# A change to a kernel

A Trainium2 kernel in Tile. Each change is traced through the code before it is run; then its result is given, and at the end why.

## The inputs

From the reference program:

~~~python
D_MODEL = 1024
BATCH = 1
SEQ = 256
DEPTH = 2
CHUNK = 64
HEAD_DIM = 64
N_MIX_HEADS = D_MODEL // HEAD_DIM
MEM_HEADS = 4
SELF_HEADS = N_MIX_HEADS - MEM_HEADS
SWA_KV_HEADS = 3
SWA_GROUP = SELF_HEADS // SWA_KV_HEADS
WINDOW = 128
WINDOW_CHUNKS = WINDOW // CHUNK
ROT_DIM = HEAD_DIM // 4
ROT_HALF = ROT_DIM // 2
ROPE_THETA = 500000.0
FOX_BLOCK = 128
MEM_LEN = 256
D_FF = ((8 * D_MODEL // 3 + 127) // 128) * 128
N_EXPERTS = 8
TOP_K = 2
EXPERT_BLOCK = 128
LN_EPS = 1e-5
NEG = -1e30
ATTN_SCALE = HEAD_DIM ** -0.5
DN_ALPHA = (2.0 * DEPTH) ** 0.25
DN_BETA = (8.0 * DEPTH) ** -0.25
N_SWA_LAYERS = (DEPTH + 1) // 2
N_FOX_LAYERS = DEPTH // 2
SWA_IN = (SELF_HEADS + 2 * SWA_KV_HEADS + MEM_HEADS) * HEAD_DIM
FOX_IN = (3 * SELF_HEADS + MEM_HEADS) * HEAD_DIM + SELF_HEADS
N_META = 16
ROPE_THETA_2 = 10000.0
EPS = 1e-6
A_HEADS = 4
A_DK = 128
A_DV = 128
A_CONV = 4
B_HEADS = 4
B_DH = 128
IDX_HEADS = 8
IDX_DIM = 64
TOPK_MAX = 256
TOPK_DIV = 4
Q_BLOCK = 64
def setup_inputs(seed=0):
    out = dict(first_inputs(seed))
    for name, value in second_inputs(seed + 1).items():
        if name != "x":
            out[name + "_2"] = value
    return out
def setup_inputs(seed=0):
    import zlib
    import numpy as np
    out = dict(_drawn_inputs(seed))
    spreads = {}
    factors = {'attn_sinks': 8.0,
     'a_out_norm_2': 5.472,
     'q_norm_2': 8.0,
     'k_norm_2': 8.0,
     'kidx_norm_2': 4.041,
     'norm_ffn_2': 2.687}
    for name, (base, spread) in spreads.items():
        noise = np.random.default_rng([zlib.crc32(name.encode()), seed]).standard_normal(out[name].shape)
        drawn = base * np.exp(spread * noise) if base else spread * noise
        out[name] = __import__('jax').numpy.asarray(drawn.astype(out[name].dtype))
    for name, factor in factors.items():
        out[name] = (out[name] * factor).astype(out[name].dtype)
    return out
~~~

## The kernel

This version passes the check below. Parts that the changes do not touch are left out, as marked.

~~~python
import math
from contextlib import ExitStack
import numpy as np
import concourse.bass as bass
import concourse.tile as tile
from concourse import mybir
from concourse.bass import ds
F = mybir.dt.float32
R = mybir.dt.float32r
BF = mybir.dt.bfloat16
I32 = mybir.dt.int32
U32 = mybir.dt.uint32
AF = mybir.ActivationFunctionType
OP = mybir.AluOpType
AX = mybir.AxisListType
D = 1024
KB = 8
S = 256
NM = 16
T2 = S + NM
DFF = 2816
FB = DFF // 128
CH = ((0, NM), (NM, 128), (NM + 128, 128))
TWO = [(0, 128), (128, 128)]
# ... lines 25 to 29 left out
def make_consts():
    p = np.arange(128)
    cols = {}
    cols["ident"] = np.eye(128)
    cols["ones"] = np.ones((128, 128))
    cols["mean"] = np.full((128, 128), 1.0 / D)
# ... lines 36 to 46 left out
    cols["inv1"], cols["sgn1"], cols["perm1"] = inv, sgn, perm
    cols["causal"] = np.where(p[None, :] <= p[:, None], 0.0, NEG)
    cols["ustrict"] = (p[:, None] < p[None, :]) * 1.0
    cols["iota"] = np.tile(p[None, :], (128, 1)) * 1.0
    cols["ones1"] = np.ones((128, 1))
    cols["iota8"] = np.tile(np.arange(8)[None, :], (128, 1)) * 1.0
# ... lines 53 to 57 left out
    cols["fsel"] = sel
# ... lines 59 to 61 left out
    cols["half"] = a
# ... lines 63 to 66 left out
    cols["swam"] = b
    cols["uincl"] = (p[:, None] <= p[None, :]) * 1.0
# ... lines 69 to 71 left out
    cols["selhl"] = z
    rot = []
    for dim in (128, 64):
# ... lines 75 to 78 left out
        rot += [np.concatenate([c, c] * rep, 0), np.concatenate([s, -s] * rep, 0)]
    cols["rot"] = np.concatenate(rot, 1)
# ... lines 81 to 83 left out
        same = (p[:, None] // (2 * b)) == (p[None, :] // (2 * b))
# ... lines 85 to 87 left out
    cols["lev"] = np.concatenate(lev, 1)
    off, parts, n = {}, [], 0
    for k, v in cols.items():
        off[k] = (n, v.shape[1])
        n += v.shape[1]
        parts.append(v.astype(np.float32))
    return np.concatenate(parts, 1), off
# ... lines 95 to 101 left out
    def tile(self, l, k0, n, c0, c):
        key = (k0, n, c0, c)
        if key not in self.places:
            self.places[key] = self.used
            self.used += 128 * n * c
            assert self.used <= self.size
        o = self.places[key]
        l = ds(l, 1) if isinstance(l, int) else l
        return self.ap[l, o:o + 128 * n * c].rearrange("o (p x) -> (o p) x", p=128)
# ... lines 111 to 118 left out
def make_vectors(i):
    blocks = lambda a: np.asarray(a).reshape(-1, 128).T
    rows = lambda a: np.tile(np.asarray(a).reshape(1, -1), (128, 1))
    cut = lambda w: np.asarray(w).reshape(8, 128, -1).transpose(1, 0, 2).reshape(128, -1)
    low = lambda a: np.concatenate([a, np.zeros((128 - a.shape[0], a.shape[1]), np.float32)], 0)
    w2 = np.asarray(i["w_in_2"])
    cols = {k: blocks(i[k]) for k in ("ln_attn_g", "ln_attn_b", "ln_ffn_g", "ln_ffn_b", "norm_mix_2", "norm_ffn_2",
                                      "b_gate_2", "conv_a_2", "conv_ffn_2", "a_out_norm_2", "q_norm_2", "k_norm_2")}
    cols["kidx_norm_2"] = low(np.asarray(i["kidx_norm_2"]).T)
    for k in ("attn_sinks", "b_router", "dt_bias_2", "a_log_2"):
        cols[k] = rows(i[k])
    cols["b_forget"] = low(np.asarray(i["b_forget"]).T)
    cols["meta"] = cut(np.asarray(i["meta_tokens_2"]).T)
# ... lines 132 to 138 stand in the diff
        n += v.shape[1]
    return np.ascontiguousarray(np.concatenate(list(cols.values()), 1)), off
class Kern:
    def __init__(self, ctx, tc, ins, out, cst, coff, dbg=None, stop=None):
        self.ctx, self.tc, self.nc, self.i, self.out = ctx, tc, tc.nc, ins, out
        self.dbg = dbg or (lambda *a: None)
        self.stop = stop
        ep = ctx.enter_context
        self.cp = ep(tc.tile_pool(name="cst", bufs=1))
        self.ap_ = ep(tc.tile_pool(name="act", bufs=1))
        self.cst_d, self.coff = cst, coff
# ... lines 150 to 152 left out
        self.sums = {}
        self.piece = 1024, 1024
    def acc(self):
        return self.ps.tile([128, 512], F, tag="acc", name="acc", bufs=self.nps[0])
    def pt(self):
        return self.ps.tile([128, 512], F, tag="pt", name="pt", bufs=self.nps[1])
    def sc(self):
        return self.ps.tile([128, 512], F, tag="sc", name="sc", bufs=self.nps[2])
# ... lines 161 to 166 left out
    def ax(self):
        return self.ps.tile([128, 512], F, tag="ax", name="ax", bufs=1)
    def idle(self, tag):
        return self.ap_.tile([128, KB * T2], F, tag=tag, name="raw" + tag, bufs=2 if tag != "xa" else 1)[:, :2048]
    def x_a(self):
        return self.ap_.tile([128, KB, T2], F, tag="xa", name="xa", bufs=1)
    def x_b(self):
        return self.mp.tile([128, KB, S], F, tag="xb", name="xb", bufs=1)
    def pair(self, T=T2):
        h = self.ap_.tile([128, KB, T2], R, tag="xh", name="xh", bufs=2)
        l = self.ap_.tile([128, KB, T2], R, tag="xl", name="xl", bufs=2)
        return h[:, :, :T], l[:, :, :T]
    def split(self, h, l, src, scale=None):
        nc = self.nc
        nc.scalar.activation(h, src, AF.Copy)
        nc.vector.tensor_tensor(l, src, h.bitcast(F), op=OP.subtract)
# ... lines 183 to 186 left out
    def load_w(self, src, kb, c):
        nc = self.nc
        raw = self.ahead.pop(0) if self.ahead else None
        h = self.wp.tile([128, 2048], R, tag="wh", name="wh", bufs=self.nwb[1])
        l = self.wp.tile([128, 2048], R, tag="wl", name="wl", bufs=self.nwb[1])
        n = kb * c
        if raw is None:
            raw = self.fetch(src, kb, c)
        for i in range(0, n, self.piece[0]):
            o = slice(i, min(i + self.piece[0], n))
            nc.scalar.activation(h[:, o], raw[:, o], AF.Copy)
        for i in range(0, n, self.piece[1]):
            o = slice(i, min(i + self.piece[1], n))
            nc.vector.tensor_tensor(l[:, o], raw[:, o], h[:, o].bitcast(F), op=OP.subtract)
        return (h[:, :n].rearrange("p (k c) -> p k c", k=kb),
                l[:, :n].rearrange("p (k c) -> p k c", k=kb))
    def kgroups(self, nk, c):
        per = max(1, 2048 // c)
# ... lines 205 to 211 left out
    def linear(self, xs, w, c0, c, blocks, T, evac, tokmajor=(), accs=None, raws=None):
        nc = self.nc
        xh, xl = xs
        nk = xh.shape[1]
        gs = self.kgroups(nk, c)
        fb = []
        for b in blocks:
            if isinstance(b, tuple):
                o, m = b
                fb.append((m, (lambda o, m: (lambda a: a[:, ds(o, m)]))(o, m)))
            else:
                fb.append((128, b))
        units = [("f", i) for i in range(len(fb))]
        for i, (o, m, ev) in enumerate(tokmajor):
            units += [("t", i, tt) for tt in range((T + 127) // 128)]
        ps = {u: self.acc() for u in units} if len(gs) > 1 else {}
        for k0, n in gs:
            wh, wl = self.load_w(w(k0, n, c0, c), n, c)
            for u in units:
                if len(gs) == 1:
                    ps[u] = self.acc()
                for j in range(n):
                    k = k0 + j
                    st, sp = k == 0, k == nk - 1
                    if u[0] == "f":
                        m, f = fb[u[1]]
                        o = ps[u][:m, :T]
                        nc.tensor.matmul(o, f(wh[:, j]), xh[:, k], start=st, stop=False)
                        nc.tensor.matmul(o, f(wh[:, j]), xl[:, k], start=False, stop=False)
                        nc.tensor.matmul(o, f(wl[:, j]), xh[:, k], start=False, stop=sp)
                    else:
                        off, m, ev = tokmajor[u[1]]
                        t0 = u[2] * 128
                        tn = min(128, T - t0)
                        o = ps[u][:tn, :m]
                        nc.tensor.matmul(o, xh[:, k, ds(t0, tn)], wh[:, j, ds(off, m)], start=st, stop=False)
                        nc.tensor.matmul(o, xl[:, k, ds(t0, tn)], wh[:, j, ds(off, m)], start=False, stop=False)
                        nc.tensor.matmul(o, xh[:, k, ds(t0, tn)], wl[:, j, ds(off, m)], start=False, stop=sp)
                    if sp:
                        if u[0] == "f":
                            evac(u[1], o)
                        else:
                            ev(u[2], o)
    def consts(self):
# ... lines 256 to 260 left out
        self.ident = self.c["ident"]
# ... lines 262 to 265 left out
    def vectors(self):
        nc = self.nc
        self.identb = self.cp.tile([128, 128], BF, name="identb")
        nc.vector.tensor_copy(self.identb, self.ident)
        self.causb = self.cp.tile([128, 128], BF, name="causb")
        nc.vector.tensor_copy(self.causb, self.c["causal"])
        o = self.i["off"]
        n = o["meta"][0]
        vt = self.cp.tile([128, n], F, name="vec")
        nc.scalar.dma_start(vt, self.i["vec"][:, :n])
# ... lines 276 to 285 left out
        self.vn = {k: v[k] for k in ("a_out_norm_2", "q_norm_2", "k_norm_2", "kidx_norm_2")}
        self.sinks, self.brout, self.bforg = v["attn_sinks"], v["b_router"], v["b_forget"][:12]
    def late(self, pool, name):
        a, w = self.i["off"][name]
        t = pool.tile([128, w], F, name=name)
        self.nc.scalar.dma_start(t, self.i["vec"][:, ds(a, w)])
        return t.rearrange("p (k c) -> p k c", k=KB)
    def load_x(self, x, xh, xl, w):
        nc = self.nc
        raw = self.raw()
        for k in range(0, KB, 2):
            o = slice(k, k + 2)
# ... lines 298 to 302 left out
        for k in range(0, KB, 2):
            o = slice(k, k + 2)
            self.split(xh[:, o], xl[:, o], x[:, o])
# ... lines 306 to 349 left out
    def ln_mean(self, z, k, n):
        if k == 0:
            self.lm = self.sc()[:, :S]
        a = self.add_up("z", z[:, k], k) if k < n else z[:, k]
        if k >= n - 1:
            self.nc.tensor.matmul(self.lm, self.c["mean"], a, start=k == max(n - 1, 0), stop=k == KB - 1)
    def layer_norm(self, z, g, b, xh, xl, done=None):
        nc = self.nc
        q = self.pt()[:, :2]
        self.zero(q, True, False)
        for k in range(KB):
# ... lines 361 to 368 left out
        p = self.sc()[:, :S]
        for t in range(2):
            nc.tensor.matmul(p[:, ds(t * 128, 128)], y[:, t:t + 1].to_broadcast([128, 128]), self.ident,
                             start=True, stop=True)
        for k in range(KB):
# ... lines 374 to 381 left out
    def attend(self, pool, qs, ks, vs, outs, nk, extra=None, sink=None):
        nc = self.nc
        P = {}
        for t in range(2):
            n = nk[t] * 128
            pvs = [self.sc()[:, :2 * n].rearrange("p (b k) -> p b k", b=2) for _ in range(2)]
# ... lines 388 to 390 left out
            for b in range(2):
                for h in range(2):
                    sl = slice(h * 64, h * 64 + 64)
                    nc.tensor.matmul(pvs[h][:, b], qs[b][sl, ds(t * 128, 128)], ks(b, h)[:, :n],
                                     start=b == 0 and not extra, stop=b == 1, skip_group_check=True)
            for h, pv in enumerate(pvs):
# ... lines 397 to 415 left out
        for b in range(2):
            pts = []
            for h in range(2):
                p = self.pt()
                segs = {}
                c = 0
                for kt in range(2):
                    for t in range(2):
                        if kt < nk[t]:
                            nc.tensor.transpose(p[:, ds(c, 128)], P[t, h][:, b, ds(kt * 128, 128)], self.ident)
# ... lines 426 to 428 left out
                if h == 0:
                    nc.scalar.activation(pT[:, :c], p[:, :c], AF.Copy)
# ... lines 431 to 433 left out
            o = self.pt()
# ... lines 435 to 440 left out
            self.split(outs[b][0], outs[b][1], o[:, :S])
# ... lines 442 to 445 left out
    def mem_tokens(self, pool):
        raw = self.fetch(self.i["mem"], KB, S)
# ... lines 448 to 461 left out
    def residual(self, z, x, w, xs, alpha=ALPHA):
        nc = self.nc
        def ev(k, p):
            nc.vector.scalar_tensor_tensor(z[:, k], x[:, k], alpha, p, op0=OP.mult, op1=OP.add)
            self.ln_mean(z, k, 6)
# ... lines 467 to 469 left out
    def layer0(self):
        nc, I, tc = self.nc, self.i, self.tc
# ... lines 472 to 540 left out
        with tc.tile_pool(name="f0", bufs=1) as pool:
# ... lines 542 to 544 left out
            for j in range(0, FB, 4):
# ... lines 546 to 549 left out
                def ev(b, p):
                    nc.vector.tensor_tensor(sa[b], sa[b], p, op=OP.mult)
                    self.split(gh[:, j + b], gl[:, j + b], sa[b])
# ... lines 553 to 558 left out
    def layer1(self, x, xh, xl):
        nc, I, tc = self.nc, self.i, self.tc
# ... lines 561 to 638 left out
    def moe(self, x, xh, xl):
        nc, I, tc = self.nc, self.i, self.tc
        c = self.c
        with tc.tile_pool(name="moe", bufs=1) as pool:
# ... lines 643 to 646 left out
            w2 = pool.tile([128, KB, 16], R, name="wr2")
# ... lines 648 to 737 left out
    def gather(self, pool, xt, of, first=False):
# ... lines 739 to 759 left out
        for i, (_, gate) in enumerate(of):
# ... lines 761 to 765 left out
            gs = pool.tile([128, 1], F, tag="gs", name="gs", bufs=3)
# ... lines 767 to 769 left out
            nc.vector.tensor_copy(gs, p[:, 256:257])
            got.append(([a[:, :, ds(i * 128, 128)] for a in xe], ohT, gs))
        return got
    def pair_y(self, pool, dt=R):
        return pool.tile([128, 2, D], dt, tag="yp", name="yp", bufs=1)
    def in_tiles(self, wi):
        for j in range(0, FB, 4):
            w = min(4, FB - j) * 128
            for base in (0, DFF):
                for k0, n in self.kgroups(KB, w):
                    yield wi(k0, n, base + j * 128, w), n, w
    def expert_in(self, pool, xe, wi):
        nc = self.nc
        gh = pool.tile([128, FB, 128], R, tag="egh", name="egh", bufs=1)
        gl = pool.tile([128, FB, 128], R, tag="egl", name="egl", bufs=1)
        tiles = self.in_tiles(wi)
        def turn(j, nb, g):
            p = self.pt()
            for b in range(nb):
                nc.tensor.transpose(p[:, ds(b * 128, 128)], g[:, ds(b * 128, 128)], self.ident)
            self.split(gh[:, j:j + nb], gl[:, j:j + nb], p[:, :nb * 128].rearrange("p (j t) -> p j t", j=nb))
        last = None
        for j in range(0, FB, 4):
# ... lines 793 to 795 left out
            for base in (0, DFF):
                a = self.acc()[:, :w]
                ab.append(a)
                for k0, n in self.kgroups(KB, w):
                    wh, wl = self.load_w(*next(tiles))
                    for q in range(n):
                        k = k0 + q
                        nc.tensor.matmul(a, xe[0][:, k], wh[:, q], start=k == 0, stop=False)
                        nc.tensor.matmul(a, xe[1][:, k], wh[:, q], start=False, stop=False)
                        nc.tensor.matmul(a, xe[0][:, k], wl[:, q], start=False, stop=k == KB - 1)
# ... lines 806 to 813 left out
    def expert_out(self, pool, gT, got, wo, y, x=None):
        nc = self.nc
        gh, gl = gT
        xe, ohT, gs = got
        ys = [self.acc() for _ in range(2)]
        for k0 in range(0, FB, 2):
            wh, wl = self.load_w(wo(k0, 2, 0, D), 2, D)
            for q in range(2):
                k = k0 + q
                for h in range(2):
                    o = ds(h * 512, 512)
                    nc.tensor.matmul(ys[h], gh[:, k], wh[:, q, o], start=k == 0, stop=False)
                    nc.tensor.matmul(ys[h], gl[:, k], wh[:, q, o], start=False, stop=False)
                    nc.tensor.matmul(ys[h], gh[:, k], wl[:, q, o], start=False, stop=k == FB - 1)
        yp = self.pair_y(pool)
        yh, yl = yp[:, 0], yp[:, 1]
        for h in range(2):
            o = ds(h * 512, 512)
            nc.scalar.activation(yh[:, o], ys[h], AF.Copy, scale=gs)
            nc.vector.scalar_tensor_tensor(yl[:, o], ys[h], gs, yh[:, o].bitcast(F), op0=OP.mult, op1=OP.subtract)
        for b in range(0, KB, 2):
            p = self.sc()
# ... lines 836 to 844 left out
    def consts2(self, pool):
        nc, I = self.nc, self.i
# ... lines 847 to 850 left out
        self.selhl = pool.tile([128, 8], R, name="selhlr")
# ... lines 852 to 859 left out
        for t0, tn in CH:
            nc.vector.tensor_copy(self.caus3[:, ds(t0, tn)], self.causb[:, :tn])
# ... lines 862 to 869 left out
    def rsq(self, y, x, tag="rq"):
# ... lines 871 to 884 left out
    def stat(self, h, k):
        nc = self.nc
        if k == 0:
            self.st = self.sc()[:, :3]
            self.zero(self.st, True, False)
        sq = self.square(h[:, k], k, 7)
        for c, (t0, tn) in enumerate(CH) if k >= 7 - 1 else ():
            nc.tensor.matmul(self.st[:tn, c:c + 1], sq[:, ds(t0, tn)], self.c["mean"][:, :1], start=False, stop=False)
        if k == KB - 1:
# ... lines 894 to 896 left out
    def ready(self, h, k, g):
# ... lines 898 to 901 left out
        nc.scalar.activation(a, h[:, k], AF.Copy, scale=g[:, k:k + 1])
        nc.vector.scalar_tensor_tensor(b, h[:, k], g[:, k:k + 1], a.bitcast(F), op0=OP.mult, op1=OP.subtract)
        self.stat(h, k)
    def rms(self):
# ... lines 906 to 908 left out
        q = self.sc()[:, :T2]
        for c, (t0, tn) in enumerate(CH):
            nc.tensor.matmul(q[:, ds(t0, tn)], self.ry[:tn, c:c + 1].to_broadcast([tn, 128]), self.ident[:tn, :tn],
                             start=True, stop=True)
        self.rq = self.ap_.tile([128, T2], F, tag="sumz", name="rq", bufs=1)
        nc.scalar.activation(self.rq, q, AF.Copy)
    def normed(self, h, g):
        nc = self.nc
        nh, nl = self.pair()
        for k in range(KB):
            t = self.ap_.tile([128, T2], F, tag="sq", name="sq", bufs=2)
            nc.vector.tensor_tensor(t, h[:, k], self.rq, op=OP.mult)
            nc.scalar.activation(nh[:, k], t, AF.Copy, scale=g[:, k:k + 1])
            nc.vector.scalar_tensor_tensor(nl[:, k], t, g[:, k:k + 1], nh[:, k].bitcast(F),
                                           op0=OP.mult, op1=OP.subtract)
        return nh, nl
    def scaled(self, pool, evac, t0=0):
        def ev(b, p):
            t = pool.tile([128, T2], F, tag="vf", name="vf", bufs=2)[:, t0:]
            self.nc.vector.tensor_tensor(t, p, self.rq[:, t0:], op=OP.mult)
            evac(b, t)
        return ev
    def part(self, xs, t0):
        return tuple(a[:, :, t0:] for a in xs)
    def mlp(self, l, h):
        nc, I = self.nc, self.i
        t0, t1 = (NM - 2, NM) if l else (0, 0)
        self.rms()
        cw = self.convf[l]
        w = I["w_up_2"][l]
        Tg, Tn = T2 - t0, T2 - t1
        pad = t0 + 2 - t1
        with self.tc.tile_pool(name="f2", bufs=1) as pool:
            gh = pool.tile([128, FB, Tn], R, name="gh")
            gl = pool.tile([128, FB, Tn], R, name="gl")
            for j in range(0, FB, 2):
                sa = [pool.tile([128, Tn], F, tag="sa", name="sa", bufs=5) for _ in range(2)]
                def ev1(b, p):
# ... lines 947 to 949 left out
                    nc.scalar.activation(r[:, pad:], p, AF.Copy)
# ... lines 951 to 955 left out
                def ev2(b, p):
                    nc.vector.tensor_tensor(sa[b], sa[b], p, op=OP.mult)
                    self.split(gh[:, j + b], gl[:, j + b], sa[b])
                u = n if j else self.hg
                self.linear(self.part(u, t0), w, j * 128, 256, TWO, Tg, ev1 if j else self.scaled(pool, ev1, t0))
                if not j:
                    n = self.normed(h, self.v["norm_ffn_2"][:, l])
                self.linear(self.part(u, t1), w, DFF + j * 128, 256, TWO, Tn, ev2 if j else self.scaled(pool, ev2, t1))
            def ev(k, p):
                nc.vector.tensor_tensor(h[:, k, t1:], h[:, k, t1:], p, op=OP.add)
                if l:
                    nc.sync.dma_start(self.out[:, ds(k * S, S)], h[:, k, NM:])
                else:
                    self.ready(h, k, self.v["norm_mix_2"][:, 1])
            for c in range(4):
                self.linear((gh, gl), I["w_down_2"][l], c * 256, 256, TWO, Tn, lambda b, p: ev(c * 2 + b, p))
    def mixer(self, l, h):
        nc, I = self.nc, self.i
        self.rms()
        w = I["w_in_2"][l]
        t0 = NM - 2 if l else 0
        Tn = T2 - t0
        with self.tc.tile_pool(name="mx", bufs=1) as pool:
            self.mxp = pool
            n = self.normed(h, self.v["norm_mix_2"][:, l])
            qk = self.ap_.tile([128, KB, T2], F, tag="xh", name="qk", bufs=2)
            bi = self.ap_.tile([128, KB, T2], F, tag="xl", name="bi", bufs=2)
            tm = self.gates(l, self.hg, w, pool)
            Bv = pool.tile([128, 3, 4, 128], F, name="Bv")
            cw = self.convw[l]
            def conv(d, p, i):
                r = pool.tile([128, 3 + T2], F, tag="cr", name="cr", bufs=2)
                nc.gpsimd.memset(r[:, :3], 0.0)
                nc.scalar.activation(r[:, 3:], p, AF.Copy)
                nc.scalar.activation(d, p, AF.Copy, scale=cw[:, 3, i:i + 1])
# ... lines 991 to 993 left out
            def part(j0):
                for j in (j0, j0 + 2):
                    ev = lambda b, p: conv(qk[:, j + b], p, j + b)
                    first = j == 4
                    self.linear(self.hg if first else n, w, j * 128, 256, TWO, T2, self.scaled(pool, ev) if first else ev)
                return self.delta_norm(qk, j0, pool)
            def keys():
                rw = self.rows(part(4), pool, self.pt())
                for j in range(4):
                    p = self.pt()[:, :T2]
                    self.bcast(rw, j, p)
                    nc.vector.tensor_tensor(qk[:, 4 + j], qk[:, 4 + j], p, op=OP.mult)
            def queries():
                nc.vector.tensor_scalar(tm["rq"], part(0), 128.0 ** -0.5, None, op0=OP.mult)
                nc.vector.tensor_tensor(tm["rqe"], tm["rq"], tm["eg"], op=OP.mult)
            def ev(b, p, j):
                d = pool.tile([128, T2], F, tag="vf", name="vf", bufs=2)
                conv(d, p, 8 + j + b)
                self.to_tokens(d, lambda c: Bv[:CH[c][1], c, j + b], self.ax(),
                               lambda c: tm["be"][:CH[c][1], c, j + b:j + b + 1])
            def values():
                for j in range(0, 4, 2):
                    self.linear(n, w, 1024 + j * 128, 256, TWO, T2, lambda b, p: ev(b, p, j))
            keys()
            dn = self.deltanet(l, qk, Bv, tm, pool)
# ... lines 1019 to 1021 left out
            ob = pool.tile([128, KB, Tn], R, name="ob")
            self.sparse(l, n, w, bi, tm, pool, ob, t0)
# ... lines 1024 to 1026 left out
            for j in list(range(8, 16, 2)) + list(range(0, 8, 2)):
                self.linear(nt, I["w_gate_2"][l], j * 128, 256, TWO, Tn,
                            lambda b, p: nc.scalar.activation(gt[:, j + b], p, AF.Tanh, scale=0.5,
                                                              bias=self.bgh[:, l, j + b:j + b + 1]))
            oa = self.ap_.tile([128, KB, T2], R, tag="xh", name="oa", bufs=2)[:, :, :Tn]
            def ev(b, p):
                z = pool.tile([128, T2], F, tag="vf", name="vf", bufs=2)[:, t0:]
                nc.scalar.activation(z, p, AF.Tanh, scale=0.5)
                nc.vector.scalar_tensor_tensor(z, z, 1.0, p, op0=OP.add, op1=OP.mult)
                q = qk[:, b, t0:]
                nc.vector.tensor_tensor(q, q, z, op=OP.mult)
                self.split(oa[:, b], oa[:, 4 + b], q)
            for j in range(0, 4, 2):
                self.linear(nt, w, 1536 + j * 128, 256, TWO, Tn, lambda b, p: ev(j + b, p))
# ... lines 1041 to 1045 left out
            for br in (1, 0):
                for c in range(2):
                    def ev(b, p):
                        g = gt[:, br * 8 + c * 4 + b]
                        nc.vector.scalar_tensor_tensor(g, g, 1.0, p, op0=OP.add, op1=OP.mult)
                        if not br:
                            nc.vector.tensor_tensor(g, g, gt[:, 8 + c * 4 + b], op=OP.add)
                            self.split(y[0][:, c * 4 + b], y[1][:, c * 4 + b], g)
                    self.linear(ab[br], I["w_branch_b_2" if br else "w_branch_a_2"][l], c * 512, 512, four, Tn, ev)
            def ev(k, p):
                nc.vector.scalar_tensor_tensor(h[:, k, t0:], p, 0.5, h[:, k, t0:], op0=OP.mult, op1=OP.add)
                self.ready(h, k, self.v["norm_ffn_2"][:, l])
            for c in range(4):
                self.linear(y, I["w_out_2"][l], c * 256, 256, TWO, Tn, lambda b, p: ev(c * 2 + b, p))
    def to_tokens(self, src, dst, p, scale=None):
        nc = self.nc
        for c, (t0, tn) in enumerate(CH):
            nc.tensor.transpose(p[:tn, ds(c * 128, 128)], src[:, ds(t0, tn)], self.ident)
        for c, (t0, tn) in enumerate(CH):
            nc.scalar.activation(dst(c), p[:tn, ds(c * 128, 128)], AF.Copy, scale=scale(c) if scale else 1.0)
    def rows(self, src, pool, p):
        nc = self.nc
        m = src.shape[2]
        rw = pool.tile([40, T2], R, tag="rw", name="rw", bufs=1)
        nc.gpsimd.memset(rw.bitcast(F), 0.0)
        p = p[:m, :T2]
        for c, (t0, tn) in enumerate(CH):
            nc.tensor.transpose(p[:, ds(t0, tn)], src[:tn, c], self.ident[:tn, :tn])
        nc.scalar.activation(rw[:m], p, AF.Copy)
        nc.vector.tensor_tensor(rw[32:32 + m], p, rw[:m].bitcast(F), op=OP.subtract)
        return rw
    def bcast(self, rw, j, p, stop=True):
# ... lines 1078 to 1099 stand in the diff
        f = pool.tile([128, 8, 12], F, name="gf")
        x, a, s, u = (f[:, j] for j in range(4))
        v3 = lambda t: t.rearrange("p (c h) -> p c h", c=3)
        bc = lambda t: t[:, l, None, :].to_broadcast([128, 3, 4])
        nc.vector.tensor_tensor(v3(x), tk[:, :, 0:4], bc(self.dtb), op=OP.add)
        self.log1p_exp_neg_abs(a, s, u, x)
        nc.vector.scalar_tensor_tensor(s, x, 0.0, a, op0=OP.max, op1=OP.add)
        nc.vector.tensor_tensor(v3(s), v3(s), bc(self.nA), op=OP.mult)
        q = self.pt()[:, :24]
        self.zero(q)
        for c, (t0, tn) in enumerate(CH):
# ... lines 1111 to 1117 stand in the diff
        nc.scalar.activation(tm["gc"], q[:, :, 0:4], AF.Copy)
        nc.vector.tensor_scalar(tm["ngc"], q[:, :, 0:4], -1.0, None, op0=OP.mult)
        nc.vector.tensor_tensor(v3(x), q[:, :, 4:8], tm["ngc"], op=OP.add)
        nc.scalar.activation(tm["er"], v3(x), AF.Exp)
        nc.scalar.activation(tm["egl"], q[:, :, 4:8], AF.Exp)
        nc.scalar.activation(tm["eg"], tm["gc"], AF.Exp)
        nc.scalar.activation(tm["be"], tk[:, :, 4:8], AF.Tanh, scale=0.5)
        nc.vector.tensor_scalar(tm["be"], tm["be"], 0.5, 0.5, op0=OP.mult, op1=OP.add)
        nc.vector.scalar_tensor_tensor(tm["nbg"], tm["eg"], -1.0, tm["be"], op0=OP.mult, op1=OP.mult)
        tm["iw"] = pool.tile([128, 3, 8], F, name="iw")
        nc.vector.tensor_scalar(tm["iw"], tk[:, :, 8:16], 8.0 ** -0.5 * 64.0 ** -0.5, None, op0=OP.mult)
        rw = self.rows(tm["ngc"], pool, self.pt())
        De = [self.t2(pool, "De", c, 2) for c in range(3)]
        for j in range(4):
            p = self.pt()[:, :T2]
            self.bcast(rw, j, p, stop=False)
            nc.tensor.matmul(p, self.identb, self.caus3, start=False, stop=True)
            for c, (t0, tn) in enumerate(CH):
                nc.scalar.activation(De[c][:, j], p[:tn, ds(t0, tn)], AF.Exp, bias=tm["gc"][:tn, c, j:j + 1])
        tm["De"] = De
        return tm
    def t2(self, pool, name, c, bufs, cols=None):
        n = CH[c][1]
        m = cols or n
# ... lines 1142 to 1144 left out
    def delta_norm(self, qk, j0, pool):
# ... lines 1146 to 1148 left out
        for j in range(4):
            sq = self.ap_.tile([128, T2], F, tag="sq", name="sq", bufs=2)
            nc.scalar.activation(sq, qk[:, j0 + j], AF.Square)
            for c, (t0, tn) in enumerate(CH):
                nc.tensor.matmul(p[:tn, c * 4 + j:c * 4 + j + 1], sq[:, ds(t0, tn)], self.c["ones1"],
# ... lines 1154 to 1158 left out
    def deltanet(self, l, qk, Bv, tm, pool):
        nc = self.nc
        t2 = lambda name, c, bufs, cols=None: self.t2(pool, name, c, bufs, cols)
        pt = lambda m, n: self.pt()[:m, :4 * n].rearrange("p (j s) -> p j s", j=4)
        De = tm["De"]
        col = lambda k, c, j: tm[k][:CH[c][1], c, j:j + 1]
        M, A, AT, kd, U, T = ([None] * 3 for _ in range(6))
        cs = [(c, ds(t0, n), n) for c, (t0, n) in enumerate(CH)]
        for c, sl, n in cs:
            M[c], T[c], U[c] = t2("M", c, 2), t2("T", c, 2), t2("U", c, 2)
            p = pt(n, n)
# ... lines 1170 to 1176 left out
            nc.vector.tensor_tensor(T[c], T[c], b4(self.ident), op=OP.add)
            p = pt(n, n)
            for j in range(4):
                nc.tensor.transpose(p[:, j], T[c][:, j], self.ident[:n, :n])
            nc.scalar.activation(U[c], p, AF.Copy)
        b, lv = 2, 0
        while b < 128:
            for c, sl, n in cs:
# ... lines 1185 to 1190 left out
                p = pt(n, hf)
# ... lines 1192 to 1194 left out
                p = pt(n, hf)
# ... lines 1196 to 1199 left out
                if 2 * b < n:
                    p = pt(n, n)
                    for j in range(4):
                        nc.tensor.transpose(p[:, j], U[c][:, j], self.ident[:n, :n])
                    nc.scalar.activation(T[c], p, AF.Copy)
            b, lv = 2 * b, lv + 1
        yield
        for c, sl, n in cs:
            A = t2("A", c, 1)
            p = pt(n, n)
# ... lines 1210 to 1213 left out
            p = pt(n, n)
            for j in range(4):
                nc.tensor.transpose(p[:, j], A[:, j], self.ident[:n, :n])
            nc.scalar.activation(AT[c], p, AF.Copy)
            if c < 2:
                kd[c] = t2("kd", c, 1, 128)
                p = pt(n, 128)
                for j in range(4):
                    nc.tensor.transpose(p[:, j], qk[:, 4 + j, sl], self.ident)
                for j in range(4):
                    nc.scalar.activation(kd[c][:, j], p[:, j], AF.Copy, scale=col("er", c, j))
        St, vn = [None] * 3, [None] * 3
        for c, sl, n in cs:
            Z = Bv[:n, c]
            if c:
                p = pt(n, 128)
# ... lines 1230 to 1235 left out
            p = pt(n, 128)
# ... lines 1237 to 1239 left out
            nc.scalar.activation(vn[c], p, AF.Copy)
            if c < 2:
                p = pt(128, 128)
# ... lines 1243 to 1247 left out
                else:
                    for j in range(4):
                        nc.vector.scalar_tensor_tensor(S1[:, j], St[c][:, j], tm["egl"][:, c, j:j + 1], p[:, j],
                                                       op0=OP.mult, op1=OP.add)
                St[c + 1] = S1
        for c, sl, n in cs:
            o = pool.tile([128, 4, 128], F, tag="A", name="A", bufs=1)[:n]
            if c:
                p = pt(n, 128)
                for j in range(4):
                    nc.tensor.matmul(p[:, j], qk[:, j, sl], St[c][:, j], start=True, stop=True)
                for j in range(4):
                    nc.scalar.activation(o[:, j], p[:, j], AF.Copy, scale=col("rqe", c, j))
            p = pt(n, 128)
            for j in range(4):
                nc.tensor.matmul(p[:, j], AT[c][:, j], vn[c][:, j], start=True, stop=True)
            for j in range(4):
                if c:
                    nc.vector.scalar_tensor_tensor(o[:, j], p[:, j], col("rq", c, j), o[:, j],
                                                   op0=OP.mult, op1=OP.add)
                else:
                    nc.vector.tensor_scalar(o[:, j], p[:, j], col("rq", c, j), None, op0=OP.mult)
            ss, y = self.small(4, "osm", 4), self.small(4, "osm", 4)
            for j in range(4):
                sq = self.ap_.tile([128, T2], F, tag="sq", name="sq", bufs=2)[:, :128]
                nc.scalar.activation(sq[:n], o[:, j], AF.Square, accum_out=ss[:n, j:j + 1])
            nc.vector.tensor_scalar(ss[:n], ss[:n], 1.0 / 128, 1e-6, op0=OP.mult, op1=OP.add)
            self.rsq(y[:n], ss[:n], "or")
            nc.vector.tensor_tensor(o, o, y[:n, :, None].to_broadcast([n, 4, 128]), op=OP.mult)
            p = pt(128, n)
            for j in range(4):
                nc.tensor.transpose(p[:, j], o[:, j], self.ident[:n, :n])
# ... lines 1280 to 1286 stand in the diff
        def normed(ss, d, p, i, gain):
            np_ = p.shape[0]
            n = ss.shape[1] // 3
            sq = self.ap_.tile([128, T2], F, tag="sq", name="sq", bufs=2)[:np_]
            nc.scalar.activation(sq, p, AF.Square)
            nc.scalar.activation(d, p, AF.Copy, scale=gain[:np_])
            for c, (t0, tn) in enumerate(CH):
                nc.tensor.matmul(ss[:tn, c * n + i:c * n + i + 1], sq[:, ds(t0, tn)], self.c["ones1"][:np_],
                                 start=True, stop=True)
        def rope(x, half, dst=None):
            np_, m = x.shape[0], x.shape[1]
            u = pool.tile([128, 2, T2], F, tag="ru", name="ru", bufs=2)[:np_, :m]
            cs, sn = self.rot[:, 0 if half == 64 else 2], self.rot[:, 1 if half == 64 else 3]
            bc = lambda a, s: a[s, None, :].to_broadcast([s.stop - s.start, m, T2])
            for p0 in range(0, np_, half):
                a, b = slice(p0, p0 + half), slice(p0 ^ half, (p0 ^ half) + half)
                nc.vector.tensor_tensor(u[b], x[a], bc(sn, a), op=OP.mult)
            nc.gpsimd.tensor_tensor(x, x, bc(cs, slice(0, np_)), op=OP.mult)
            for d in dst or [x]:
                nc.vector.tensor_tensor(d, x, u, op=OP.add)
        def sums(p, n):
            self.zero(p[:, :n])
            return p[:, :n]
        def inverses(ss, dim):
            x, y = self.small(ss.shape[1]), self.small(ss.shape[1])
            nc.vector.tensor_scalar(x, ss, 1.0 / dim, 1e-6, op0=OP.mult, op1=OP.add)
            self.rsq(y, x)
            return y.rearrange("p (c i) -> p c i", c=3)
# ... lines 1315 to 1326 stand in the diff
        self.bcast(rw, 0, p)
        nc.vector.tensor_tensor(ik, ik, p, op=OP.mult)
        ikd = pool.tile([128, T2], F, name="ikd")
        rope(ik[:, None], 32, [ikd[0:64, None], ikd[64:128, None]])
        bms = []
        for t in range(2):
            q0 = NM + t * 128
            m = (t + 1) * 128
# ... lines 1335 to 1346 stand in the diff
                        hd = (b0 + b) * 2 + hh
                        iw = tm["iw"][:, 1 + t, hd:hd + 1]
                        if first:
                            nc.vector.tensor_scalar(acc, rl[:, ds(b * m, m)], iw, None, op0=OP.mult)
                        else:
                            nc.vector.scalar_tensor_tensor(acc, rl[:, ds(b * m, m)], iw, acc, op0=OP.mult, op1=OP.add)
                        first = False
            nc.vector.memset(acc[0:64, m - 64:m], -1e38)
            m8 = pool.tile([128, 8], F, tag="m8", name="m8", bufs=2)
            for i in range(8):
                nc.vector.max(m8, acc)
                nc.vector.match_replace(acc, m8, acc, -3e38)
            bm = pool.tile([128, T2], BF, tag="bm", name="bm", bufs=2)[:, :NM + m]
            nc.vector.memset(bm[:, :NM], 0.0)
            nc.vector.tensor_scalar(bm[:, NM:], acc, -2e38, NEG, op0=OP.is_gt, op1=OP.mult)
            bms.append(bm)
        ss = sums(self.ax(), 15)
        def ev(b, p):
            if b == 0:
                normed(ss, bk, p, 4, g["k_norm_2"])
            else:
                bv = pool.tile([128, T2], F, tag="vf", name="vf", bufs=2)
                nc.scalar.activation(bv, p, AF.Copy)
                self.to_tokens(bv, lambda c: vk[:CH[c][1], c], self.sc())
        self.linear(n, w, 2568, 256, TWO, T2, ev)
        for j in (0, 2):
            self.linear(n, w, 2056 + j * 128, 256, TWO, T2,
                        lambda b, p: normed(ss, bi[:, j + b], p, j + b, g["q_norm_2"]))
        y3 = inverses(ss, 128)
        scale = 128.0 ** -0.5
        rq = pool.tile([128, 2, 3, 4], F, name="rqs")
        nc.vector.tensor_scalar(rq[:, 0], y3[:, :, :4], scale, None, op0=OP.mult)
        nc.vector.tensor_scalar(rq[:, 1], y3[:, :, :4], -scale, None, op0=OP.mult)
        rw = self.rows(y3[:, :, 4:5], pool, self.sc())
        p = self.sc()[:, :T2]
# ... lines 1382 to 1384 left out
        for j in (0, 2):
            rope(bi[:, j:j + 2], 64)
        p = self.sc()[:NM, :64].rearrange("p (j k) -> p j k", j=4)
        for j in range(4):
            nc.tensor.matmul(p[:, j], bi[:, j, :NM], bk[:, :NM], start=True, stop=True)
        sm = pool.tile([128, 4, 4], F, tag="ssm", name="ssm", bufs=3)[:NM]
        pe = pool.tile([NM, 4, NM], F, name="pem")
        b3 = lambda a: a[:, :, None].to_broadcast([NM, 4, NM])
        nc.vector.tensor_reduce(sm[:, 0], p, axis=AX.X, op=OP.max)
        nc.vector.tensor_tensor(pe, p, b3(sm[:, 0]), op=OP.subtract)
        nc.vector.tensor_tensor(pe, pe, b3(rq[:NM, 0, 0]), op=OP.mult)
# ... lines 1396 to 1399 left out
        p = self.sc()[:NM, :64]
        for j in range(4):
            nc.tensor.transpose(p[:, ds(j * NM, NM)], pe[:, j], self.ident[:NM, :NM])
        pT = pool.tile([NM, 64], F, name="pTm")
        nc.vector.tensor_copy(pT, p)
        def out(p, q0):
            o = ds(max(q0 - t0, 0), p.shape[2])
            self.split(ob[:, :4, o], ob[:, 4:, o], p)
        p = self.sc()[:, :64]
        nc.tensor.matmul(p, vk[:NM, 0], pT, start=True, stop=True)
        out(p.rearrange("p (j t) -> p j t", j=4)[:, :, t0:], 0)
        for t in range(2):
            q0 = NM + t * 128
            m = NM + (t + 1) * 128
            sm = pool.tile([128, 4, 4], F, tag="ssm", name="ssm", bufs=3)
            pes = []
            for j in range(4):
                p = self.sc()[:, :m]
                nc.tensor.matmul(p, bi[:, j, ds(q0, 128)], bk[:, :m], start=True, stop=False)
# ... lines 1419 to 1421 left out
                nc.vector.tensor_tensor(sm[:, 1, j:j + 1], sm[:, 0, j:j + 1], rq[:, 1, 1 + t, j:j + 1], op=OP.mult)
                nc.scalar.activation(pe, p, AF.Exp, scale=rq[:, 0, 1 + t, j:j + 1], bias=sm[:, 1, j:j + 1],
# ... lines 1424 to 1427 left out
            po = self.sc()
            segs = [(0, NM)] + [(NM + i * 128, 128) for i in range(t + 1)]
            for si, (k0, kn) in enumerate(segs):
                p = self.sc()
                for j in range(4):
                    nc.tensor.transpose(p[:kn, ds(j * 128, 128)], pes[j][:, ds(k0, kn)], self.ident)
                pT = pool.tile([128, 512], F, tag="s2", name="s2", bufs=2)[:kn]
                nc.scalar.activation(pT, p[:kn], AF.Copy)
                nc.tensor.matmul(po, vk[:kn, si], pT, start=si == 0, stop=si == len(segs) - 1)
            out(po.rearrange("p (j t) -> p j t", j=4), q0)
    def run(self):
        tc = self.tc
        psum = lambda name: tc.tile_pool(name=name, bufs=1, space=bass.MemoryType.PSUM)
        with ExitStack() as sb:
            with psum("ps") as self.ps:
# ... lines 1443 to 1460 left out
            with psum("ps2") as self.ps:
# ... lines 1462 to 1473 left out
def build(inputs, dbg=None, stop=None):
# ... lines 1475 to 1480 left out
    for name in ("x", "mem"):
        aps[name] = given(name, np.asarray(inputs[name])[0].T.reshape(KB, 128, S).transpose(1, 0, 2).reshape(128, KB * S))
    aps["positions"] = given("positions", np.asarray(inputs["positions"]))
    vec, aps["off"] = make_vectors(inputs)
    aps["vec"] = given("vec", vec)
    for name in _WEIGHTS:
        aps[name] = Packed(nc, name, np.asarray(inputs[name]))
    cst, off = make_consts()
    cst_ap = given("cst", cst)
    out = nc.dram_tensor("out_0_dram", (128, KB * S), F, kind="ExternalOutput").ap()
    with tile.TileContext(nc) as tc:
        with ExitStack() as ctx:
            k = Kern(ctx, tc, aps, out, cst_ap, off, dbg(nc) if dbg else None, stop)
# ... lines 1494 to 1497 left out
def kernel(**inputs):
# ... lines 1499 to 1502 left out
    return np.ascontiguousarray(o.reshape(128, KB, S).transpose(2, 1, 0)).reshape(1, S, D)
~~~

## The check

Each version is built for the chip and then run in the instruction-level simulator with its race detector on. The run must end, and the outputs must be finite and agree with the reference within bounds. A version can fail by a data race, a semaphore race, a deadlock, NaN or inf, wrong values, a read of memory that it has not written, or a refusal by the build. The simulator fills memory that was never written with NaN and refuses most reads of bytes that still belong to an earlier tile. Tile gives a tile its slot at its first write; tiles of one tag take their slots in the order in which the code first writes them, while other ready work may be reordered; a deadlock over slots is found when the kernel is built.

## Change 1, to the kernel above

~~~diff
--- before.py
+++ after.py
@@ -132,7 +132,7 @@
     cols["wf"] = cut(np.asarray(i["w_in_fox"])[0, :, 2560:])
     cols["wr"] = cut(np.asarray(i["w_router"])[0])
     for l in range(2):
-        cols[f"ws{l}"] = cut(np.concatenate([w2[l][:, 2048:2056], w2[l][:, 3400:3408]], 1))
+        cols[f"ws{l}"] = cut(np.concatenate([w2[l][:, 3336:3400], w2[l][:, 2048:2056], w2[l][:, 3400:3408]], 1))
     off, n = {}, 0
     for k, v in cols.items():
         off[k] = (n, v.shape[1])
@@ -1078,22 +1078,20 @@
         self.nc.tensor.matmul(p, self.selhl[:40, j:j + 1].to_broadcast([40, p.shape[0]]), rw, start=True, stop=stop)
     def gates(self, l, n, w, pool):
         nc, I = self.nc, self.i
-        ws = self.late(pool, f"ws{l}")
-        wh = pool.tile([128, KB, 16], R, name="wsh")
-        wl = pool.tile([128, KB, 16], R, name="wsl")
-        self.split(wh, wl, ws)
-        p = self.pt()[:16, :T2]
+        wh, wl = self.load_w(I["vec"][:, ds(I["off"][f"ws{l}"][0], KB * 80)], KB, 80)
+        p = self.pt()[:80, :T2]
         i = 0
         for k in range(KB):
             for a, b in ((wh, n[0]), (wh, n[1]), (wl, n[0])):
                 nc.tensor.matmul(p, a[:, k], b[:, k], start=i == 0, stop=i == 23)
                 i += 1
-        gs = pool.tile([128, T2], F, tag="vf", name="vf", bufs=2)[:16]
-        nc.scalar.activation(gs, p, AF.Copy)
+        gs = pool.tile([128, T2], F, name="ik")
+        nc.scalar.activation(gs[64:80], p[64:80], AF.Copy)
+        nc.vector.tensor_tensor(gs[:64], p[:64], self.rq[:64], op=OP.mult)
         q = self.pt()
         self.zero(q[:, :48])
         for c, (t0, tn) in enumerate(CH):
-            nc.tensor.transpose(q[:tn, ds(c * 16, 16)], gs[:, ds(t0, tn)], self.ident[:16, :16])
+            nc.tensor.transpose(q[:tn, ds(c * 16, 16)], gs[64:80, ds(t0, tn)], self.ident[64:80, 64:80])
         tk = pool.tile([128, 3, 16], F, name="tk")
         nc.vector.tensor_tensor(tk, q[:, :48].rearrange("p (c k) -> p c k", c=3),
                                 self.ry[:, :, None].to_broadcast([128, 3, 16]), op=OP.mult)
@@ -1111,7 +1109,7 @@
             nc.tensor.matmul(q[:tn, ds(c * 8, 4)], self.c["uincl"][:tn, :tn], v3(s)[:tn, c], start=True, stop=True)
             nc.tensor.matmul(q[:, ds(c * 8 + 4, 4)], self.c["ones"][:tn], v3(s)[:tn, c], start=True, stop=True)
         q = q.rearrange("p (c h) -> p c h", c=3)
-        tm = {}
+        tm = {"ik": gs[:64]}
         t = pool.tile([128, 9, 3, 4], F, name="tm")
         for i, k in enumerate(("gc", "ngc", "er", "egl", "eg", "be", "nbg", "rq", "rqe")):
             tm[k] = t[:, i]
@@ -1280,7 +1278,7 @@
             nc.scalar.activation(qk[:, :4, sl], p, AF.Copy, scale=self.hgain[:, l:l + 1])
     def sparse(self, l, n, w, bi, tm, pool, ob, t0):
         nc = self.nc
-        ik = pool.tile([128, T2], F, tag="vf", name="vf", bufs=2)[:64]
+        ik = tm["ik"]
         bk = pool.tile([128, T2], F, name="bk")
         vk = pool.tile([128, 3, 128], F, name="vk")
         g = {k: self.vn[k][:, l:l + 1] for k in ("q_norm_2", "k_norm_2", "kidx_norm_2")}
@@ -1315,12 +1313,8 @@
         self.linear(n, w, 2824, 256, TWO, T2, lambda b, p: nc.scalar.activation(bi[:, 4 + b], p, AF.Copy))
         rope(bi[:, 4:6], 32)
         sk = sums(self.sc(), 3)
-        def ev(b, p):
-            if b < 2:
-                nc.scalar.activation(bi[:, 6 + b], p, AF.Copy)
-            else:
-                normed(sk, ik, p, 0, g["kidx_norm_2"])
-        self.linear(n, w, 3080, 320, [(0, 128), (128, 128), (256, 64)], T2, ev)
+        normed(sk, ik, ik, 0, g["kidx_norm_2"])
+        self.linear(n, w, 3080, 256, TWO, T2, lambda b, p: nc.scalar.activation(bi[:, 6 + b], p, AF.Copy))
         rope(bi[:, 6:8], 32)
         rw = self.rows(inverses(sk, 64), pool, self.sc())
         p = self.sc()[:64, :T2]
@@ -1335,12 +1329,13 @@
             acc = pool.tile([128, S], F, tag="iacc", name="iacc", bufs=1)[:, :m]
             first = True
             for b0 in (0, 2):
-                for hh in range(2):
-                    s_ = slice(hh * 64, hh * 64 + 64)
-                    p = self.sc()[:, :2 * m].rearrange("p (b k) -> p b k", b=2)
-                    for b in range(2):
-                        nc.tensor.matmul(p[:, b], bi[s_, 4 + b0 + b, ds(q0, 128)], ikd[s_, ds(NM, m)],
+                ps = [self.sc()[:, :2 * m].rearrange("p (b k) -> p b k", b=2) for _ in range(2)]
+                for b in range(2):
+                    for hh in range(2):
+                        s_ = slice(hh * 64, hh * 64 + 64)
+                        nc.tensor.matmul(ps[hh][:, b], bi[s_, 4 + b0 + b, ds(q0, 128)], ikd[s_, ds(NM, m)],
                                          start=True, stop=True)
+                for hh, p in enumerate(ps):
                     rl = pool.tile([128, 512], F, tag="s2", name="s2", bufs=2)[:, :2 * m]
                     nc.scalar.activation(rl, p.rearrange("p b k -> p (b k)"), AF.Relu)
                     for b in range(2):
~~~

### Trace

1. Hunks in order.
- H1: `ws{l}` grows from 16 to 80 columns per k-block: index key 3336:3400, then 2048:2056 and 3400:3408.
- H2: `gates` loads through `load_w` (tags `wh`, `wl`, raw from `fetch`). PSUM `pt` becomes `[:80, :272]`. `gs` becomes its own tile `ik`, written at rows 64:80 (ScalarE) and 0:64 (VectorE, times `rq`). The transposes read rows 64:80.
- H3: `tm["ik"] = gs[:64]`.
- H4: `sparse` takes `ik` from `tm`, no longer from tag `vf`.
- H5: `normed(sk, ik, ik, ...)` runs in place. The linear at 3080 shrinks from 320 to 256 columns.
- H6: two `sc` tiles are live at once, and the index matmuls interleave over `hh`.

2. H1. `cut` reshapes [1024, 80] to [128, 8·80 = 640], k-major. The old linear at 3080 had its third block at offset 256, width 64, which is columns 3336:3400. These match the new leading 64 columns. Offsets come from `off`, so `ws1` moves by itself. The resident `vt` covers only `[:, :o["meta"][0]]`, and `ws` lies after `meta`, so `vt` keeps its size.

3. H2, the load. `n = kb * c = 640`, within the 2048 of `wh` and `wl`. The piece loops run once over 0:640. The view `p (k c)` with k=8 gives `wh[:, k]` as [128, 80], the order that `cut` wrote. The source is a 2D DRAM AP [128, 640], the same form that `Packed.tile` returns. The body of `fetch` is left out.

4. Could `load_w` pick up another weight? `raw = self.ahead.pop(0) if self.ahead else None` ignores `src` when the list holds a prefetch. `gates` is now the first `load_w` caller of `mixer`, so a raw queued for `keys()` would be consumed here and every later one shifted. The printed `mlp` and `mixer` lines add nothing to `ahead`. At l=1 the last calls before `mixer` are the `w_down_2` linears of `mlp`, each popping an entry if one is left, so no printed line leaves an entry there. At l=0 the lines of `run` that precede `mixer` are left out. On the printed lines `raw is None` and `fetch` runs.

5. The matmul group. 8 × 3 = 24 matmuls, i = 0..23, with `start=i == 0` and `stop=i == 23`. The output is 80 partitions × 272 fp32 = 1088 bytes, inside one 2 KiB bank. The stationary operand has 80 float32r columns and the moving operand is `self.hg`. The first matmul has `start`, and every matmul names the same 80 partitions, so each accumulates onto the group's own data.

6. Is the index key scaled as before? Before, `ik` came from `n = normed(h, g)`, which is h·rq·g. Now it comes from `self.hg`. `ready` writes h·g without `rq`, and `scaled` multiplies such products by `self.rq` afterwards. The new line `tensor_tensor(gs[:64], p[:64], self.rq[:64], op=OP.mult)` does that. `rq` is written in `rms()` at the top of `mixer`, broadcast over all 128 partitions, so rows 0:64 carry the per-token factor. `sparse` receives the `n` that `mixer` built from `norm_mix_2[:, l]`. The product agrees up to rounding order. The gate rows 64:80 stay unscaled and get `self.ry` in the `tk` line as before.

7. Evacuation of `p`. ScalarE reads partitions 64:80 and VectorE reads 0:64 of the same bank. The Trainium skill, "PSUM — Partial Sum Buffer", states that a collision needs the same bank and the same 32-partition quadrant. Here the readers use quadrant 2 against quadrants 0 and 1. The VectorE op has one PSUM input and one SBUF input, all starting at partition 0. Both ops depend on the matmul group through the tile `p`. Rows 80:128 of `gs` are never written, and the only reads are `gs[64:80]` and `gs[:64]`.

8. The transposes. The data is `gs[64:80, ds(t0, tn)]` and the identity is `ident[64:80, 64:80]`, a 16×16 identity block. The Trainium skill, "TensorE: Matmul & The Clock Gate", requires the row tile to match where both operands start, at 0, 32, 64 or 96. Both start at 64, and the output starts at partition 0. For c=0, 1, 2 the outputs are `q[:16, 0:16]`, `q[:128, 16:32]` and `q[:128, 32:48]`, all from row tile 64. The body of `zero` is left out. It writes the same columns first, so the tile dependency records that overlap. Column order is 2048:2056 then 3400:3408, so `tk[:, :, 0:4]`, `4:8` and `8:16` keep their meaning.

9. H3 and H4, lifetime. `ik` now has its own name in pool `mx` with `bufs=1`, so the `vf` rotation in `values()` and `scaled` cannot take its bytes between `gates` and `sparse`. `gates` gives up its `vf` slot, which eases that tag. The pool is reopened per layer, so l=1 gets a fresh `ik`. For space, `ik` adds 1088 bytes per partition, and `ws`, `wsh` and `wsl` free 3 × 8·16·4 = 1536.

10. H5, in place. `activation(sq, p, AF.Square)` reads `ik`, then `activation(d, p, AF.Copy, scale=gain[:np_])` overwrites it with identical input and output patterns. `np_ = 64`. The sum of squares uses `sq`, taken before the gain, as in the old order. The write after read on `ik` is a tracked tile dependency. `sk` has 3 columns, so n=1 and columns 0, 1, 2 get `start=True, stop=True` writes.

11. H5, slots. `sk` holds one `sc` slot across the linear, which uses only `acc`, and `inverses(sk, 64)` releases it. The linear has c=256, so `per` = 8 and there is one group of 2048 columns. It writes `bi[:, 6]` and `bi[:, 7]` from 3080:3336 as before. The 320-wide tile is no longer requested, so `Packed` uses less room.

12. H6. For t=0, m=128 and each tile uses 256 columns. For t=1, m=256 and it uses 512, a full bank. The write order is ps[0] b0, ps[1] b0, ps[0] b1, ps[1] b1, so two `sc` slots must be held together. Does the tag have two? In the same function `po = self.sc()` accumulates across segments while `p = self.sc()` is written inside the loop, which already needs two. The earlier `sc` tiles (`sk`, the `rows` tile, the `bcast` tile) have all their readers before `ikd` exists, so they release. Row tile 0 writes only ps[0] and row tile 64 only ps[1], in separate banks. The second `start=True` in a bank clears bits, not data, and nothing accumulates. The readout order is hh then b, so with b0=0 `hd` runs 0, 2, 1, 3 and with b0=2 it runs 4, 6, 5, 7, as before. `first` holds only for the first term.

13. Weighing. No printed line gives a race, an unwritten read, a slot cycle or a changed value. The riskiest new access is the `load_w` call in `gates`, which rests on `self.ahead` being empty and on the unprinted `fetch`. Next is the transpose from partition 64, closed by `self.ident[64:80, 64:80]` starting on the same partition as the data. The forecast is a pass, with wrong values from a shifted prefetch, or a build refusal of the 80-column operand, as the remaining risks.

Verdict before the run: it passes the check (chance of passing: 76 in 100).

### Result

The version failed with a data race.

~~~text
PsumBankConflict: PSUM bank conflict (core 0): PE WRITE(pt_12393) and the earlier PE WRITE(pt_12393) both use PSUM bank 3, partitions 0-31, and nothing orders them: the earlier instruction is PE instruction #7223 and engine PE is only synchronized with PE instructions through #7221. PSUM collision: two Tensor Engine matmuls from different row tiles (stationary operands at SBUF partitions 0 and 64, tiling mode 32x128) write the same PSUM bank quadrant (partitions 0-127 and 0-15) without ordering. The PE array runs different row tiles of one tiling mode concurrently; on trn2 this is NRT error 1004 (PSUM_COLLISION) at 4 or more fp32 columns per matmul and silently wrong sums at 1-2 columns.
Prior Instruction I-12394 :  PE Matmult out=[dt.float32@pt_12393_set:[[512, 128], [1, 48]]] in=[dt.bfloat16@zb_70_set:[[128, 1], [1, 48]], dt.bfloat16@zb_70_set:[[128, 1], [1, 128]]] start_tensor_calc=True stop_tensor_calc=True tile_size=(32, 128) tile_position=(0, 0) ldweights=False 
Current Instruction I-12395 :  PE Matmult wait:S[Activation_49]>=914 out=[dt.float32@pt_12393_set:[[512, 16], [1, 16]]] in=[dt.float32@cst_67_set+58112:[[907, 16], [1, 16]], dt.float32@ik_12390_set+17408:[[272, 16], [1, 16]]] start_tensor_calc=True stop_tensor_calc=True is_transpose=True tile_size=(32, 32) tile_position=(64, 0) 
~~~

## Trying a fix

The message names two PE writes to `pt_12393`, bank 3. The earlier, I-12394, covers 128 partitions and 48 columns from `zb_70` at tile position (0, 0): `self.zero(q[:, :48])`. The current one, I-12395, is the c=0 transpose of `ik_12390` into 16 partitions, at position (64, 0). PE is known complete only through #7221, before #7223. With `gs` at row 0 both writes shared a row tile; change 1's `gs[64:80]` transpose moved the second, and queue order does not cover different row tiles of one tiling mode. The zeros remain necessary, because c=0 fills 16 rows while `tk` reads 128. A repair must order fill and transposes: a VectorE fill puts a tracked cross-engine wait between them and keeps the new row layout. The index matmuls already give each row tile its own `ps` bank.

~~~diff
--- before.py
+++ after.py
@@ -1090,5 +1090,5 @@
         nc.vector.tensor_tensor(gs[:64], p[:64], self.rq[:64], op=OP.mult)
         q = self.pt()
-        self.zero(q[:, :48])
+        nc.vector.memset(q[:, :48], 0.0)
         for c, (t0, tn) in enumerate(CH):
             nc.tensor.transpose(q[:tn, ds(c * 16, 16)], gs[64:80, ds(t0, tn)], self.ident[64:80, 64:80])
~~~

The fill leaves PE, so each transpose waits for VectorE, which itself waits for the slot's earlier users. All three transposes then use row tile 64, and `tk` still finds zeros in rows 16:128 of the first 16 columns. The fp32 fill is legal in PSUM and adds no tile. Remaining risks are the unprinted `fetch` and `ahead` behaviour, which could give wrong values, and a later conflict or slot problem in `sparse`. A pass is likely. Chance of passing: 80 in 100.

The patched version passed the check.

The run confirms that with the VectorE fill the pair no longer conflicts and that values agree; the patched version was not run on a chip. The patch cures the fault: the fill is now another engine's write, so the transposes wait for it. It moves the fill onto VectorE's queue and gives up no part of the change. The risks that the try named for `fetch` and `ahead` rested on left-out lines.

## Why change 1 failed

The rule is in the message and in the Trainium skill, "PSUM — Partial Sum Buffer": different row tiles must not write one bank at once, and software has to order them. Before the change the fill and the transposes all ran from row tile 0, where queue order suffices. By that page a chip is likely harmed too, with error 1004 at four or more fp32 columns, if the writes overlap.

The trace in hindsight. Step 8 stood at the fault and closed it wrongly: "It writes the same columns first, so the tile dependency records that overlap." It assumed that a recorded dependency yields a completion wait. Two TensorE instructions get queue order only, which does not hold across row tiles of one tiling mode. The step noted "all from row tile 64" but never asked which engine and row tile the other writer of `q` used.

The body of `zero` is not printed, but several of its calls are. In `stat`, `self.zero(self.st, True, False)` precedes a `start=False` accumulation, which suggests a matmul with start and stop flags; `self.zero(q, True, False)` in `layer_norm` has the same form. Its row tile was likely 0, matching the old `ident[:16, :16]` transposes, and the message later showed it. Step 12 applied the row-tile test to `ps`, and holds; step 8 needed it for `q`. Step 13's claim that no printed line gives a race is false, and so is its remark that the transpose from partition 64 is closed by the identity starting on the data's partition.

To carry over. When a change moves a matmul's or transpose's operands to another start partition, list every other TensorE write into the same PSUM tile, zeroing helpers included, and compare row tiles. Writes from different row tiles of one tiling mode into one bank quadrant need a real wait, an explicit drain, separate banks or a move to one row tile, since queue order does not separate them.
